# A change to a kernel

A Trainium2 kernel in raw Bass. Each change is traced through the code before it is run; then its result is given, and at the end why.

## The inputs

From the reference program:

~~~python
D_MODEL = 1024
BATCH = 1
SEQ = 1024
DEPTH = 1
HEAD_DIM = 64
N_Q_HEADS = D_MODEL // HEAD_DIM
N_KV_HEADS = 2
GQA_GROUP = N_Q_HEADS // N_KV_HEADS
WINDOW = 128
ATTN_WIDTH = N_Q_HEADS * HEAD_DIM
KV_WIDTH = N_KV_HEADS * HEAD_DIM
N_BUCKETS = 32
MAX_DISTANCE = 128
SGU_WIDTH = D_MODEL
SGU_GROUPS = 8
SGU_GROUP_DIM = SGU_WIDTH // SGU_GROUPS
CHUNK = 128
N_BRANCHES = 2
EPS = 1e-6
NEG_INF = -1e30
SPLITS = (ATTN_WIDTH, KV_WIDTH, KV_WIDTH, ATTN_WIDTH, SGU_WIDTH, SGU_WIDTH, SGU_WIDTH, D_MODEL, D_MODEL)
IN_COLS = 2 * ATTN_WIDTH + 2 * KV_WIDTH + 3 * SGU_WIDTH + N_BRANCHES * D_MODEL
kernel_name = "hybrid_swa_sink_gmlp_gated_block"
_drawn_inputs = setup_inputs
def setup_inputs(seed: int = 0) -> dict:
    key = jax.random.key(seed)
    ks = jax.random.split(key, 16)
    f32 = jnp.float32
    nrm = lambda k, shape, s: jax.random.normal(k, shape, f32) * s
    return {
        "x": nrm(ks[0], (BATCH, SEQ, D_MODEL), 1.0),
        "rel_bias": nrm(ks[1], (N_BUCKETS, N_Q_HEADS), 0.5),
        "pre_norm": 1.0 + nrm(ks[2], (DEPTH, D_MODEL), 0.05),
        "post_norm": 1.0 + nrm(ks[3], (DEPTH, D_MODEL), 0.05),
        "w_in": nrm(ks[4], (DEPTH, D_MODEL, IN_COLS), D_MODEL ** -0.5),
        "sinks": nrm(ks[5], (DEPTH, N_Q_HEADS), 0.5),
        "sgu_ln_g": 1.0 + nrm(ks[6], (DEPTH, SGU_WIDTH), 0.05),
        "sgu_ln_b": nrm(ks[7], (DEPTH, SGU_WIDTH), 0.02),
        "w_spatial": nrm(ks[8], (DEPTH, SGU_GROUPS, CHUNK, CHUNK), CHUNK ** -0.5),
        "b_spatial": 1.0 + nrm(ks[9], (DEPTH, SGU_GROUPS, CHUNK), 0.1),
        "w_branch_a": nrm(ks[10], (DEPTH, ATTN_WIDTH, D_MODEL), ATTN_WIDTH ** -0.5),
        "w_branch_b": nrm(ks[11], (DEPTH, SGU_WIDTH, D_MODEL), SGU_WIDTH ** -0.5),
        "w_out": nrm(ks[12], (DEPTH, D_MODEL, D_MODEL), D_MODEL ** -0.5),
    }
def setup_inputs(seed=0):
    import zlib
    import numpy as np
    out = dict(_drawn_inputs(seed))
    spreads = {}
    factors = {'sinks': 8.0, 'sgu_ln_g': 2.929, 'sgu_ln_b': 7.314}
    for name, (base, spread) in spreads.items():
        noise = np.random.default_rng([zlib.crc32(name.encode()), seed]).standard_normal(out[name].shape)
        drawn = base * np.exp(spread * noise) if base else spread * noise
        out[name] = __import__('jax').numpy.asarray(drawn.astype(out[name].dtype))
    for name, factor in factors.items():
        out[name] = (out[name] * factor).astype(out[name].dtype)
    return out
~~~

## The kernel

This version passes the check below. Parts that the changes do not touch are left out, as marked.

~~~python
import numpy as np
import concourse.bass as bass
from concourse import mybir
from contextlib import ExitStack
P = 128
D_MODEL = 1024
SEQ = 1024
HEAD_DIM = 64
N_HEADS = D_MODEL // HEAD_DIM
N_KV = 2
KT = D_MODEL // P
NT = SEQ // P
HALF = 512
N_BUCKETS = 32
MAX_DISTANCE = 128
WINDOW = 128
EPS = 1e-6
NEG_INF = -1e30
PAIRS = N_HEADS // 2
PAIRS_PER_KV = PAIRS // N_KV
Q_COL = 0
K_COL = Q_COL + D_MODEL
V_COL = K_COL + N_KV * HEAD_DIM
GA_COL = V_COL + N_KV * HEAD_DIM
U_COL = GA_COL + D_MODEL
VB_COL = U_COL + D_MODEL
GB_COL = VB_COL + D_MODEL
MGA_COL = GB_COL + D_MODEL
MGB_COL = MGA_COL + D_MODEL
N_U = NT
N_MB = N_U + 2 * KT
N_KVU = N_MB + 2 * KT
N_ATT = N_KVU + 2
N_YA = N_ATT + 3 * PAIRS
N_OUT = N_YA + KT
BIAS_ROW = 3 * P
# ... lines 37 to 44 left out
    def __init__(self, eng, sem):
        self.eng, self.sem, self.base, self.k = eng, sem, 0, 0
# ... lines 47 to 50 left out
    def at(self, base):
        self.base, self.k = base, 0
def build(nc, x, rel_bias, pre_norm, post_norm, w_in, sinks, sgu_ln_g, sgu_ln_b,
# ... lines 54 to 57 left out
    ACT = mybir.ActivationFunctionType
    ALU = mybir.AluOpType
# ... lines 60 to 63 left out
    mix_d = nc.dram_tensor("mix_d", [KT, P, SEQ], f32)
    acc_d = nc.dram_tensor("acc_d", [KT, P, SEQ], f32)
    sig_d = nc.dram_tensor("sig_d", [KT, P, SEQ], f32)
    bias_d = nc.dram_tensor("bias_d", [N_HEADS, BIAS_ROW], f32)
    skew_d = nc.dram_tensor("skew_d", [N_HEADS, P, BIAS_ROW], f32)
    with ExitStack() as ctx:
        def sb(name, shape, dt=f32, scope=ctx):
            return scope.enter_context(nc.sbuf_tensor(name, shape, dt))
        def sem(name):
            return ctx.enter_context(nc.semaphore(name))
        ht_hi = sb("ht_hi", [P, KT * SEQ], f32r)
        ht_lo = sb("ht_lo", [P, KT * SEQ], f32r)
        g_hi = sb("g_hi", [P, KT * SEQ], f32r)
        g_lo = sb("g_lo", [P, KT * SEQ], f32r)
        raw = [sb(f"raw{b}", [P, 1024]) for b in range(2)]
        w_hi = [sb(f"w_hi{b}", [P, 1024], f32r) for b in range(2)]
        w_lo = [sb(f"w_lo{b}", [P, 1024], f32r) for b in range(2)]
        buf_t = sb("buf_t", [P, SEQ])
        buf_a = sb("buf_a", [P, SEQ])
        buf_b = sb("buf_b", [P, SEQ])
        junk = sb("junk", [P, SEQ], bf16)
        ident = sb("ident", [P, P])
        neg_half = sb("neg_half", [P, 1])
        ssq = sb("ssq", [P, 2])
        msq = sb("msq", [P, 2])
        rstd = sb("rstd", [P, 2])
        bn6 = sb("bn6", [P, 12])
        mean_var = sb("mean_var", [P, 2])
# ... lines 92 to 106 left out
            pre_b = sb("pre_b", [P, D_MODEL], f32, s0)
# ... lines 108 to 113 left out
            ws_hi = sb("ws_hi", [P, KT * P], f32r, s0)
            ws_lo = sb("ws_lo", [P, KT * P], f32r, s0)
# ... lines 116 to 129 left out
        acc = [ctx.enter_context(nc.psum_tensor(f"acc{b}", [P, 1024], f32)) for b in range(2)]
        ps_t = ctx.enter_context(nc.psum_tensor("ps_t", [P, 1024], f32))
        ps_m = ctx.enter_context(nc.psum_tensor("ps_m", [P, 1024], f32))
        ps_s, ps_p = ps_t[:, 0:512], ps_t[:, 512:1024]
        raw_in = [sem(f"raw_in{b}") for b in range(2)]
        hi_done, lo_done = sem("hi_done"), sem("lo_done")
        unit_done = sem("unit_done")
        acc_free = [sem(f"acc_free{b}") for b in range(2)]
        x_in = [sem(f"x_in{b}") for b in range(2)]
        pre_in, ln_in, bs_in, wsp_in = sem("pre_in"), sem("ln_in"), sem("bs_in"), sem("wsp_in")
# ... lines 140 to 144 left out
        hs_hi, hs_lo = sem("hs_hi"), sem("hs_lo")
        ht_in = [sem(f"ht_in{b}") for b in range(2)]
        vb_in = [sem(f"vb_in{b}") for b in range(4)]
        wsh_ok, wsl_ok = sem("wsh_ok"), sem("wsl_ok")
        vg_ok, var_ok, lnr_ok, vn_ok = sem("vg_ok"), sem("var_ok"), sem("lnr_ok"), sem("vn_ok")
        vnh_ok, vnl_ok = sem("vnh_ok"), sem("vnl_ok")
        mix_done, mix_ok = sem("mix_done"), sem("mix_ok")
        mix_out = [sem(f"mix_out{b}") for b in range(2)]
        mix_in, gelu_ok, gate_t_ok, um_ok, prod_ok = sem("mix_in"), sem("gelu_ok"), sem("gate_t_ok"), sem("um_ok"), sem("prod_ok")
        ghi_ok, g_ready = sem("ghi_ok"), sem("g_ready")
# ... lines 155 to 166 left out
        post_in, xr_in = sem("post_in"), [sem(f"xr_in{b}") for b in range(2)]
        mt_hi, mt_lo = sem("mt_hi"), sem("mt_lo")
        osq_ok, oms_ok, ors_ok, y_ok = sem("osq_ok"), sem("oms_ok"), sem("ors_ok"), sem("y_ok")
        y_out = [sem(f"y_out{b}") for b in range(2)]
        dve_own, pool_own, waited = sem("dve_own"), sem("pool_own"), sem("waited")
        block = ctx.enter_context(nc.Block())
        def stand_alone(eng):
            eng.sem_inc(waited, 1)
        def tile(buf, i, n=SEQ):
            return buf[:, bass.ds(i * n, n)]
        def col3(buf, i):
            return buf[:, :].rearrange("p (k s) -> p k s", k=KT)[:, :, bass.ds(i * P, P)]
        def k3(buf):
            return buf[:, :].rearrange("p (k s) -> p k s", k=KT)
        land = (raw[0], raw[1], buf_t, buf_a)
        def half(c, i=0, s=0):
            return c // 2 + (s // 2) * i if s else c // 2
        @block.sync
        def _(sp):
            def load_raw(n, b, src, col):
                sp.wait_ge(hi_done, n - 1)
                stand_alone(sp)
                sp.wait_ge(lo_done, n - 1)
                stand_alone(sp)
                sp.dma_start(raw[b][:, :].rearrange("p (k c) -> p k c", c=P),
                             src[:, :, bass.ds(col, P)]).then_inc(raw_in[b], 16)
            def load_x(t, b):
                sp.dma_start(x_b[b][:, :], x[0, bass.ds(t * P, P), :]).then_inc(x_in[b], 16)
            def load_vb(k):
                if k >= 4:
                    sp.wait_ge(hi_done, k - 3)
                    sp.wait_ge(lo_done, k - 3)
                sp.dma_start(land[k % 4][:, :], w_in_t[:, k, VB_COL:VB_COL + D_MODEL]).then_inc(vb_in[k % 4], 16)
            def copy_h(t, b):
                sp.wait_ge(hs_lo, t + 1)
                stand_alone(sp)
                for src, dst in ((w_hi[b], ht_hi), (w_lo[b], ht_lo)):
                    sp.dma_start(col3(dst, t).bitcast(f32), k3(src).bitcast(f32)).then_inc(ht_in[b], 16)
            load_x(0, 0)
            load_vb(0)
            sp.dma_start(pre_b[:, :], pre_norm[0:1, :].to_broadcast([P, D_MODEL])).then_inc(pre_in, 16)
            load_vb(1)
            sp.dma_start(buf_b[:, :].rearrange("p (g s) -> p g s", g=KT),
                         w_spatial[0].rearrange("g t s -> t g s")).then_inc(wsp_in, 16)
# ... lines 211 to 225 left out
            def next_x(t, b):
                sp.wait_ge(tr_done, t)
                load_x(t, b)
                copy_h(t - 2, b)
            next_x(2, 0)
            next_x(3, 1)
            load_raw(N_U, 0, w_in_t, U_COL)
            load_raw(N_U + 1, 1, w_in_t, GB_COL)
            with sp.Fori(2, NT // 2) as i:
                for b in range(2):
# ... lines 236 to 286 left out
            for s in range(8):
                r, hf, kk = N_OUT + s, s // 4, s % 4
                sp.wait_ge(hi_done, r - 1)
                sp.wait_ge(lo_done, r - 1)
                sp.dma_start(raw[r % 2][:, :].rearrange("p (k c) -> p k c", k=2),
                             w_out_t[:, 2 * kk:2 * kk + 2, hf * HALF:(hf + 1) * HALF]).then_inc(raw_in[r % 2], 16)
            sp.wait_ge(acc_free[1], N_OUT // 2)
            sp.dma_start(buf_t[:, :], post_norm[0:1, :].to_broadcast([P, D_MODEL])).then_inc(post_in, 16)
            def load_res(t, b):
                sp.dma_start(x_r[b][:, :], x[0, bass.ds(t * P, P), :]).then_inc(xr_in[b], 16)
            def store(t, b):
                sp.wait_ge(y_ok, t + 1)
                sp.dma_start(out[0, bass.ds(t * P, P), :], (buf_a, buf_b)[b][:, :]).then_inc(y_out[b], 16)
            load_res(0, 0)
            load_res(1, 1)
            with sp.Fori(0, NT // 2 - 1) as i:
                for b in range(2):
                    store(2 * i + b, b)
                    load_res(2 * i + b + 2, b)
            store(NT - 2, 0)
            store(NT - 1, 1)
            for b in range(2):
                sp.wait_ge(y_out[b], 16 * NT // 2)
        @block.tensor
        def _(pe):
            def products(b, lh, ll, rh, rl):
                ops = []
                for k in range(KT):
# ... lines 315 to 320 left out
            def run(ops):
                last = None
                for o, l, r, a, z in ops:
                    last = nc.tensor.matmul(o, l, r, start=a, stop=z, skip_group_check=True)
                return last
            def start_unit(n, hn, b):
                pe.wait_ge(lo_done, n + 1)
                pe.wait_ge(acc_free[b], hn)
            def unit(n, hn, b, rh, rl):
                start_unit(n, hn, b)
                run(products(b, w_hi[b], w_lo[b], rh, rl)).then_inc(unit_done, 1)
            def transpose_h(t, b):
                pe.wait_ge(h_ok, t + 1)
                for k in range(KT):
                    last = nc.tensor.transpose(ps_t[:, k * P:(k + 1) * P], x_b[b][:, k * P:(k + 1) * P], ident[:, :])
                last.then_inc(tr_done, 1)
            def mix(t):
                pe.wait_ge(vnl_ok, t + 1)
                for g in range(KT):
                    c = slice(g * P, (g + 1) * P)
                    nc.tensor.matmul(ps_m[:, c], vn_hi[:, c], ws_hi[:, c], start=True, stop=False, skip_group_check=True)
                    nc.tensor.matmul(ps_m[:, c], vn_hi[:, c], ws_lo[:, c], start=False, stop=False, skip_group_check=True)
                    last = nc.tensor.matmul(ps_m[:, c], vn_lo[:, c], ws_hi[:, c], start=False, stop=True, skip_group_check=True)
                last.then_inc(mix_done, 1)
            def vb_unit(t, b, more=True):
                pe.wait_ge(hs_lo, t + 1)
                ops = products(b, w_hi[b], w_lo[b], g_hi, g_lo)
                if more:
                    run(ops[:20])
                    transpose_h(t + 1, 1 - b)
                    ops = ops[20:]
                run(ops).then_inc(unit_done, 1)
            pe.wait_ge(const_ok, 1)
            transpose_h(0, 0)
            pe.wait_ge(wsp_ok, 1)
            pe.wait_ge(hs_lo, 1)
            for g in range(KT):
                c = slice(g * P, (g + 1) * P)
                last = nc.tensor.transpose(ps_t[:, c], buf_b[:, c], ident[:, :])
            last.then_inc(tr_done, 1)
            ops = products(0, w_hi[0], w_lo[0], g_hi, g_lo)
            for k in range(KT):
                pe.wait_ge(lo_done, k + 1)
                last = run(ops[6 * k:6 * k + 6])
                if k == KT - 2:
                    pe.wait_ge(wsl_ok, 1)
                    transpose_h(1, 1)
            last.then_inc(unit_done, 1)
            with pe.Fori(0, NT // 2 - 1) as i:
                for b in (1, 0):
                    t = 2 * i + 2 - b
                    vb_unit(t, b)
                    mix(t - 1)
            vb_unit(NT - 1, 1, more=False)
            mix(NT - 2)
            for b in range(2):
                pe.wait_ge(ht_in[b], 16 * NT)
            unit(N_U, half(N_U), 0, ht_hi, ht_lo)
            mix(NT - 1)
            unit(N_U + 1, half(N_U), 1, ht_hi, ht_lo)
            with pe.Fori(1, KT) as g:
                for b in range(2):
                    unit(N_U + b + 2 * g, half(N_U, g, 2), b, ht_hi, ht_lo)
            with pe.Fori(0, KT) as j:
                unit(N_MB + 2 * j, half(N_MB, j, 2), 0, ht_hi, ht_lo)
                pe.wait_ge(g_ready, KT)
                unit(N_MB + 1 + 2 * j, half(N_MB, j, 2), 1, g_hi, g_lo)
            unit(N_KVU, half(N_KVU), 0, ht_hi, ht_lo)
# ... lines 389 to 395 left out
            def pair(kv, p, i, c, r, final=False):
# ... lines 397 to 436 left out
                def start_ya(j):
                    start_unit(N_YA + j, half(N_YA), j)
                    if j == 0:
                        pe.wait_ge(g_ready, 2 * KT - 1)
# ... lines 441 to 443 left out
                          (lambda: start_unit(n0 + 2, half(c + 2, i, 6), r), ops_m, True)]
                if final:
                    ya = [products(j, w_hi[j], w_lo[j], g_hi, g_lo) for j in range(2)]
                    beside += [(lambda: start_ya(0), ya[0][:-6], False), (lambda: start_ya(1), ya[1][:-6], False)]
                else:
                    beside.append((lambda: start_unit(n0 + 3, half(c + 3, i, 6), 1 - r), ops_a, True))
                at = [18 + 12 * k for k in range(11)]
                m = 0
                for start, ops, ends in beside:
                    start()
                    for n, op in enumerate(ops):
                        if m in at:
                            k = at.index(m)
# ... lines 457 to 463 left out
                        m += 1
                    if ends:
                        last.then_inc(unit_done, 1)
                if final:
                    pe.wait_ge(g_ready, 2 * KT)
                    for j in range(2):
                        run(ya[j][-6:]).then_inc(unit_done, 1)
            pe.wait_ge(klo_ok, 1)
            with pe.Fori(0, PAIRS_PER_KV // 2) as i:
                for r in range(2):
# ... lines 474 to 479 left out
            with pe.Fori(1, KT // 2) as i:
                for b in range(2):
                    unit(N_YA + b + 2 * i, half(N_YA, i, 2), b, g_hi, g_lo)
            def out_half(t, b, hf, first=False):
                rh, rl = ((wo_hi, wo_lo) if hf == 0 else (g_hi[:, 0:KT * HALF], g_hi[:, KT * HALF:2 * KT * HALF]))
                for k in range(KT):
                    if first and k % 2 == 0:
                        pe.wait_ge(lo_done, N_OUT + 4 * hf + k // 2 + 1)
                    if first and hf == 0 and k == KT - 1:
                        pe.wait_ge(mt_hi, 2)
                        pe.wait_ge(mt_lo, 2)
                    for l, r, kind in ((w_hi[b], rh, 0), (w_hi[b], rl, 1), (w_lo[b], rh, 2)):
                        last = nc.tensor.matmul(acc[b][:, hf * HALF:(hf + 1) * HALF], l[:, k * P:(k + 1) * P],
                                                r[:, k * HALF:(k + 1) * HALF], start=(k == 0 and kind == 0),
                                                stop=(k == KT - 1 and kind == 2), skip_group_check=True)
                return last
            def out_start(t, i, b):
                pe.wait_ge(mt_hi, t + 2)
                pe.wait_ge(mt_lo, t + 2)
                pe.wait_ge(acc_free[b], half(N_OUT, i, 2))
            pe.wait_ge(mt_hi, 1)
            pe.wait_ge(mt_lo, 1)
            pe.wait_ge(acc_free[0], half(N_OUT))
            out_half(0, 0, 0, True)
            out_start(1, 0, 1)
            out_half(1, 1, 0)
            out_half(0, 0, 1, True).then_inc(unit_done, 1)
            out_half(1, 1, 1).then_inc(unit_done, 1)
            with pe.Fori(1, NT // 2) as i:
                for b in range(2):
                    out_start(2 * i + b, i, b)
                    out_half(2 * i + b, b, 0)
                    out_half(2 * i + b, b, 1).then_inc(unit_done, 1)
        @block.scalar
        def _(act):
            def split_hi(n, hn, b, dst=None):
                act.wait_ge(raw_in[b], 16 * (hn + 1 - N_U // 2))
                act.wait_ge(unit_done, n - 1)
                nc.scalar.activation(w_hi[b][:, :] if dst is None else dst, raw[b][:, :], ACT.Copy).then_inc(hi_done, 1)
            def vb_hi(k):
                act.wait_ge(vb_in[k % 4], 16 * (k // 4 + 1))
                nc.scalar.activation(tile(g_hi, k), land[k % 4][:, :], ACT.Copy).then_inc(hi_done, 1)
            def square_x(t, ht, b):
                act.wait_ge(x_in[b], 16 * (ht + 1))
                nc.scalar.activation(junk[:, :], x_b[b][:, :], ACT.Square, accum_out=ssq[:, b:b + 1]).then_inc(ssq_ok, 1)
            def h_hi(t, n_tr, b):
                act.wait_ge(tr_done, n_tr)
                nc.scalar.activation(w_hi[b][:, :], ps_t[:, :], ACT.Copy).then_inc(hs_hi, 1)
            def gelu_v(t, b):
                act.wait_ge(unit_done, t + 1)
                nc.scalar.activation(buf_a[:, :], acc[b][:, :], ACT.Gelu).then_inc(acc_free[b], 1)
            def vn_split(t):
                act.wait_ge(vn_ok, t + 1)
                nc.scalar.activation(vn_hi[:, :], buf_a[:, :], ACT.Copy).then_inc(vnh_ok, 1)
            for b in range(2):
                act.sem_inc(mix_out[b], 16)
            act.sem_inc(spill_out, 16)
            square_x(0, 0, 0)
            vb_hi(0)
            h_hi(0, 1, 0)
            vb_hi(1)
            act.wait_ge(tr_done, 2)
            nc.scalar.activation(ws_hi[:, :], ps_t[:, :], ACT.Copy).then_inc(wsh_ok, 1)
            vb_hi(2)
            vb_hi(3)
            square_x(1, 0, 1)
            for k in range(4, KT):
                vb_hi(k)
            h_hi(1, 3, 1)
            act.wait_ge(lo_done, KT)
            gelu_v(0, 0)
            with act.Fori(0, NT // 2 - 1) as i:
                for b in (1, 0):
# ... lines 553 to 686 left out
            def split_out(s):
                r = N_OUT + s
                act.wait_ge(raw_in[r % 2], 16 * (r // 2 + 1 - N_U // 2))
                if s >= 4:
                    act.wait_ge(unit_done, N_OUT)
                nc.scalar.activation(tile(wo_hi if s < 4 else g_hi, s % 4), raw[r % 2][:, :], ACT.Copy).then_inc(hi_done, 1)
            def tile_hi(t, b, k0=0, k1=KT):
                act.wait_ge(unit_done, N_OUT + t - 1)
                nc.scalar.activation(w_hi[b][:, k0 * P:k1 * P].rearrange("p (k s) -> p k s", k=k1 - k0),
                                     ht_hi[:, :].bitcast(f32).rearrange("p (k s) -> p k s", k=KT)[:, k0:k1, bass.ds(t * P, P)],
                                     ACT.Copy).then_inc(mt_hi, 1)
# ... lines 698 to 703 left out
            split_out(3)
            act.wait_ge(mhi_ok, KT - 1)
            tile_hi(0, 0, 0, KT - 1)
            merged_hi(KT - 1)
            def square_out(t, b):
                if isinstance(t, int):
                    act.wait_ge(osq_ok, t)
                else:
                    act.wait_ge(mt_hi, t + 3)
                act.wait_ge(unit_done, N_OUT + t + 1)
                nc.scalar.activation(junk[:, :], acc[b][:, :], ACT.Square, accum_out=ssq[:, b:b + 1]).then_inc(osq_ok, 1)
            act.wait_ge(mhi_ok, KT)
            tile_hi(0, 0, KT - 1, KT)
            tile_hi(1, 1)
            for s in range(4, 8):
                split_out(s)
            with act.Fori(0, NT // 2 - 1) as i:
                for b in range(2):
                    square_out(2 * i + b, b)
                    tile_hi(2 * i + b + 2, b)
            square_out(NT - 2, 0)
            square_out(NT - 1, 1)
        @block.gpsimd
        def _(pool):
            def split_lo(n, b):
                pool.wait_ge(hi_done, n + 1)
                nc.gpsimd.tensor_tensor(w_lo[b][:, :], raw[b][:, :], w_hi[b][:, :].bitcast(f32), ALU.subtract).then_inc(lo_done, 1)
            def split_lo_to(n, b, dst, hi):
                pool.wait_ge(hi_done, n + 1)
# ... lines 733 to 747 left out
            rsqrt_h(0, 0)
            pool.wait_ge(wsp_in, 16)
            nc.gpsimd.affine_select(out=buf_b[:, :].rearrange("p (g s) -> p g s", g=KT),
                                    in_=buf_b[:, :].rearrange("p (g s) -> p g s", g=KT), compare_op=ALU.is_ge, fill=0.0,
                                    base=0, pattern=[[0, KT], [-1, P]], channel_multiplier=1).then_inc(wsp_ok, 1)
            rsqrt_h(1, 1)
            with pool.Fori(0, NT // 2 - 1) as i:
                for b in (1, 0):
                    t = 2 * i + 2 - b
                    rsqrt_h(t + 1, 1 - b)
# ... lines 758 to 811 left out
            def split_out(s):
                r = N_OUT + s
                if s < 4:
                    split_lo_to(r, r % 2, tile(wo_lo, s), tile(wo_hi, s))
                else:
                    split_lo_to(r, r % 2, tile(g_hi, s), tile(g_hi, s - 4))
            for s in range(4):
                split_out(s)
            def rsqrt_out(t, b):
                pool.wait_ge(oms_ok, t + 1)
                nc.gpsimd.tensor_tensor(rstd[:, b:b + 1], msq[:, b:b + 1], neg_half[:, :], ALU.pow).then_inc(ors_ok, 1)
            for s in range(4, 8):
                split_out(s)
            with pool.Fori(0, NT // 2) as i:
                for b in range(2):
                    rsqrt_out(2 * i + b, b)
        @block.vector
        def _(dve):
            own = Chain(dve, dve_own)
            def mean_sq(t, b):
                dve.wait_ge(ssq_ok, t + 1)
                nc.vector.tensor_scalar(msq[:, b:b + 1], ssq[:, b:b + 1], 1.0 / D_MODEL, EPS, ALU.mult, ALU.add).then_inc(msq_ok, 1)
            def norm_h(t, b):
                dve.wait_ge(rstd_ok, t + 1)
                nc.vector.scalar_tensor_tensor(out=x_b[b][:, :], in0=x_b[b][:, :], scalar=rstd[:, b:b + 1],
                                               in1=pre_b[:, :], op0=ALU.mult, op1=ALU.mult).then_inc(h_ok, 1)
            def h_lo(t, b):
                dve.wait_ge(hs_hi, t + 1)
                nc.vector.tensor_tensor(w_lo[b][:, :], ps_t[:, :], w_hi[b][:, :].bitcast(f32), ALU.subtract).then_inc(hs_lo, 1)
            def mix_read(t, ht, b):
                dve.wait_ge(mix_done, t + 1)
                dve.wait_ge(mix_out[b], 16 * (ht + 1))
                nc.vector.tensor_tensor(mix_b[b][:, :], ps_m[:, :], bs_b[:, :], ALU.add).then_inc(mix_ok, 1)
            def layer_norm(t, ht, b):
# ... lines 846 to 855 left out
                own.link(nc.vector.tensor_tensor(buf_a[:, :], buf_a[:, :], lng_b[:, :], ALU.mult))
                nc.vector.tensor_tensor(buf_a[:, :], buf_a[:, :], lnb_b[:, :], ALU.add).then_inc(vn_ok, 1)
            LN_LINKS = 4
            def vb_lo(k):
                dve.wait_ge(hi_done, k + 1)
                nc.vector.tensor_tensor(tile(g_lo, k), land[k % 4][:, :], tile(g_hi, k).bitcast(f32), ALU.subtract).then_inc(lo_done, 1)
            mean_sq(0, 0)
            dve.wait_ge(pre_in, 16)
            norm_h(0, 0)
            vb_lo(0)
            h_lo(0, 0)
            vb_lo(1)
            dve.wait_ge(wsh_ok, 1)
            nc.vector.tensor_tensor(ws_lo[:, :], ps_t[:, :], ws_hi[:, :].bitcast(f32), ALU.subtract).then_inc(wsl_ok, 1)
            vb_lo(2)
            vb_lo(3)
            mean_sq(1, 1)
            norm_h(1, 1)
            for k in range(4, KT):
                vb_lo(k)
            h_lo(1, 1)
            dve.wait_ge(ln_in, 32)
            dve.wait_ge(bs_in, 16)
            with dve.Fori(0, NT // 2 - 1) as i:
                own.at(2 * LN_LINKS * i)
                for b in (1, 0):
                    t = 2 * i + 2 - b
                    mean_sq(t + 1, 1 - b)
                    norm_h(t + 1, 1 - b)
                    layer_norm(t - 1, i, 1 - b)
                    h_lo(t + 1, 1 - b)
                    mix_read(t - 1, i, 1 - b)
            own.at(LN_LINKS * (NT - 2))
            layer_norm(NT - 2, NT // 2 - 1, 0)
            mix_read(NT - 2, NT // 2 - 1, 0)
            layer_norm(NT - 1, NT // 2 - 1, 1)
            mix_read(NT - 1, NT // 2 - 1, 1)
            with dve.Fori(0, KT) as g:
                dve.wait_ge(acc_free[0], half(N_U + 2, g, 2))
                dve.wait_ge(mix_in, 16 * (g + 1))
                nc.vector.tensor_tensor(buf_a[:, :], buf_a[:, :], buf_b[:, :], ALU.mult).then_inc(um_ok, 1)
                dve.wait_ge(gate_t_ok, g + 1)
                nc.vector.scalar_tensor_tensor(out=buf_t[:, :], in0=buf_t[:, :], scalar=1.0, in1=acc[1][:, :],
# ... lines 899 to 996 left out
            def tile_lo(t, b, k0=0, k1=KT):
                dve.wait_ge(unit_done, N_OUT + t - 1)
                nc.vector.tensor_copy(w_lo[b][:, k0 * P:k1 * P].rearrange("p (k s) -> p k s", k=k1 - k0),
                                      ht_lo[:, :].bitcast(f32).rearrange("p (k s) -> p k s", k=KT)[:, k0:k1, bass.ds(t * P, P)]
                                      ).then_inc(mt_lo, 1)
# ... lines 1002 to 1014 left out
            merge(KT - 2, KT // 2 - 1, 0)
            dve.wait_ge(g_ready, 3 * KT - 1)
            tile_lo(0, 0, 0, KT - 1)
            merge(KT - 1, KT // 2 - 1, 1)
            dve.wait_ge(g_ready, 3 * KT)
            tile_lo(0, 0, KT - 1, KT)
            tile_lo(1, 1)
            dve.wait_ge(post_in, 16)
            def out_tile(t, b, ht, first):
                y = (buf_a, buf_b)[b]
                dve.wait_ge(osq_ok, t + 1)
                nc.vector.tensor_scalar(msq[:, b:b + 1], ssq[:, b:b + 1], 1.0 / D_MODEL, EPS, ALU.mult, ALU.add).then_inc(oms_ok, 1)
                if not first:
                    dve.wait_ge(y_out[b], 16 * ht)
                dve.wait_ge(ors_ok, t + 1)
                nc.vector.scalar_tensor_tensor(out=y[:, :], in0=acc[b][:, :], scalar=rstd[:, b:b + 1], in1=buf_t[:, :],
                                               op0=ALU.mult, op1=ALU.mult).then_inc(acc_free[b], 1)
                dve.wait_ge(acc_free[b], N_OUT // 2 + 1 + ht)
                dve.wait_ge(xr_in[b], 16 * (ht + 1))
                nc.vector.tensor_tensor(y[:, :], y[:, :], x_r[b][:, :], ALU.add).then_inc(y_ok, 1)
            out_tile(0, 0, 0, True)
            tile_lo(2, 0)
            out_tile(1, 1, 0, True)
            tile_lo(3, 1)
            with dve.Fori(1, NT // 2 - 1) as i:
                for b in range(2):
                    out_tile(2 * i + b, b, i, False)
                    tile_lo(2 * i + b + 2, b)
            for b in range(2):
                out_tile(NT - 2 + b, b, NT // 2 - 1, False)
INPUTS = ("x", "rel_bias", "pre_norm", "post_norm", "w_in", "sinks", "sgu_ln_g", "sgu_ln_b", "w_spatial",
          "b_spatial", "w_branch_a", "w_branch_b", "w_out")
def kernel(**inputs):
# ... lines 1048 to 1051 left out
    for name in INPUTS:
        a = np.ascontiguousarray(inputs[name])
        arrays["in_" + name] = a
        args.append(nc.dram_tensor("in_" + name, a.shape, mybir.dt.from_np(a.dtype), kind="ExternalInput").ap())
    args.append(nc.dram_tensor("out", inputs["x"].shape, mybir.dt.float32, kind="ExternalOutput").ap())
# ... lines 1057 to 1060 left out
~~~

## The check

Each version is built for the chip and then run in the instruction-level simulator with its race detector on. The run must end, and the outputs must be finite and agree with the reference within bounds. A version can fail by a data race, a semaphore race, a deadlock, NaN or inf, wrong values, a read of memory that it has not written, or a refusal by the build. The simulator fills memory that was never written with NaN and refuses most reads of bytes that still belong to an earlier tile. The race detector takes semaphore waits and drains, with what follows from them, as order. Queue order serves between TensorE's matmuls and transposes, except in the row-tile case below; on another engine it does not order a compute instruction's write after an earlier compute instruction's read, whatever the distance. It also counts as data races, when nothing orders them, two engines on one PSUM bank and 32-partition quadrant, reads included; two matmuls from different row tiles of one tiling mode into one bank and quadrant; and two Pool instructions in which different Q7 cores both read or both write the same 16 partitions, the cores being counted from each operand's start partition. A wait on an engine's compute instruction covers its earlier compute instructions. Most reads of SBUF or PSUM bytes last written under another tensor's name are refused, padding included.

## Change 1, to the kernel above

~~~diff
--- before.py
+++ after.py
@@ -85,6 +85,7 @@
         ident = sb("ident", [P, P])
         neg_half = sb("neg_half", [P, 1])
         ssq = sb("ssq", [P, 2])
+        ssq_h = sb("ssq_h", [P, 2])
         msq = sb("msq", [P, 2])
         rstd = sb("rstd", [P, 2])
         bn6 = sb("bn6", [P, 12])
@@ -145,6 +146,7 @@
         hs_hi, hs_lo = sem("hs_hi"), sem("hs_lo")
         ht_in = [sem(f"ht_in{b}") for b in range(2)]
         vb_in = [sem(f"vb_in{b}") for b in range(4)]
+        vb_lo_dve, vb_lo_pool = sem("vb_lo_dve"), sem("vb_lo_pool")
         wsh_ok, wsl_ok = sem("wsh_ok"), sem("wsl_ok")
         vg_ok, var_ok, lnr_ok, vn_ok = sem("vg_ok"), sem("var_ok"), sem("lnr_ok"), sem("vn_ok")
         vnh_ok, vnl_ok = sem("vnh_ok"), sem("vnl_ok")
@@ -168,6 +170,7 @@
         mt_hi, mt_lo = sem("mt_hi"), sem("mt_lo")
         osq_ok, oms_ok, ors_ok, y_ok = sem("osq_ok"), sem("oms_ok"), sem("ors_ok"), sem("y_ok")
         y_out = [sem(f"y_out{b}") for b in range(2)]
+        wo_lo_dve, half_done, yw_ok, ssum_ok = sem("wo_lo_dve"), sem("half_done"), sem("yw_ok"), sem("ssum_ok")
         dve_own, pool_own, waited = sem("dve_own"), sem("pool_own"), sem("waited")
         block = ctx.enter_context(nc.Block())
         def stand_alone(eng):
@@ -179,6 +182,18 @@
         def k3(buf):
             return buf[:, :].rearrange("p (k s) -> p k s", k=KT)
         land = (raw[0], raw[1], buf_t, buf_a)
+        vb_by_pool = (2, 4, 6)
+        vb_by_dve = tuple(k for k in range(KT) if k not in vb_by_pool)
+        def wait_wo(eng, s):
+            if s in (5, 7):
+                eng.wait_ge(wo_lo_dve, 1 if s == 5 else 2)
+            else:
+                eng.wait_ge(lo_done, N_OUT + (s if s < 5 else 5) + 1)
+        def wait_vb_lo(eng, k):
+            if k in vb_by_pool:
+                eng.wait_ge(vb_lo_pool, vb_by_pool.index(k) + 1)
+            else:
+                eng.wait_ge(vb_lo_dve, vb_by_dve.index(k) + 1)
         def half(c, i=0, s=0):
             return c // 2 + (s // 2) * i if s else c // 2
         @block.sync
@@ -194,8 +209,7 @@
                 sp.dma_start(x_b[b][:, :], x[0, bass.ds(t * P, P), :]).then_inc(x_in[b], 16)
             def load_vb(k):
                 if k >= 4:
-                    sp.wait_ge(hi_done, k - 3)
-                    sp.wait_ge(lo_done, k - 3)
+                    wait_vb_lo(sp, k - 4)
                 sp.dma_start(land[k % 4][:, :], w_in_t[:, k, VB_COL:VB_COL + D_MODEL]).then_inc(vb_in[k % 4], 16)
             def copy_h(t, b):
                 sp.wait_ge(hs_lo, t + 1)
@@ -203,8 +217,8 @@
                 for src, dst in ((w_hi[b], ht_hi), (w_lo[b], ht_lo)):
                     sp.dma_start(col3(dst, t).bitcast(f32), k3(src).bitcast(f32)).then_inc(ht_in[b], 16)
             load_x(0, 0)
+            sp.dma_start(pre_b[:, :], pre_norm[0:1, :].to_broadcast([P, D_MODEL])).then_inc(pre_in, 16)
             load_vb(0)
-            sp.dma_start(pre_b[:, :], pre_norm[0:1, :].to_broadcast([P, D_MODEL])).then_inc(pre_in, 16)
             load_vb(1)
             sp.dma_start(buf_b[:, :].rearrange("p (g s) -> p g s", g=KT),
                          w_spatial[0].rearrange("g t s -> t g s")).then_inc(wsp_in, 16)
@@ -229,6 +243,8 @@
                 copy_h(t - 2, b)
             next_x(2, 0)
             next_x(3, 1)
+            wait_vb_lo(sp, 4)
+            wait_vb_lo(sp, 5)
             load_raw(N_U, 0, w_in_t, U_COL)
             load_raw(N_U + 1, 1, w_in_t, GB_COL)
             with sp.Fori(2, NT // 2) as i:
@@ -287,7 +303,10 @@
             for s in range(8):
                 r, hf, kk = N_OUT + s, s // 4, s % 4
                 sp.wait_ge(hi_done, r - 1)
-                sp.wait_ge(lo_done, r - 1)
+                if s < 2:
+                    sp.wait_ge(lo_done, r - 1)
+                else:
+                    wait_wo(sp, s - 2)
                 sp.dma_start(raw[r % 2][:, :].rearrange("p (k c) -> p k c", k=2),
                              w_out_t[:, 2 * kk:2 * kk + 2, hf * HALF:(hf + 1) * HALF]).then_inc(raw_in[r % 2], 16)
             sp.wait_ge(acc_free[1], N_OUT // 2)
@@ -297,6 +316,11 @@
             def store(t, b):
                 sp.wait_ge(y_ok, t + 1)
                 sp.dma_start(out[0, bass.ds(t * P, P), :], (buf_a, buf_b)[b][:, :]).then_inc(y_out[b], 16)
+            def store_last():
+                for hf in range(2):
+                    sp.wait_ge(y_ok, NT + hf)
+                    cols = slice(hf * HALF, (hf + 1) * HALF)
+                    sp.dma_start(out[0, SEQ - P:SEQ, cols], buf_b[:, cols]).then_inc(y_out[1], 16)
             load_res(0, 0)
             load_res(1, 1)
             with sp.Fori(0, NT // 2 - 1) as i:
@@ -304,9 +328,9 @@
                     store(2 * i + b, b)
                     load_res(2 * i + b + 2, b)
             store(NT - 2, 0)
-            store(NT - 1, 1)
-            for b in range(2):
-                sp.wait_ge(y_out[b], 16 * NT // 2)
+            store_last()
+            sp.wait_ge(y_out[0], 16 * NT // 2)
+            sp.wait_ge(y_out[1], 16 * (NT // 2 + 1))
         @block.tensor
         def _(pe):
             def products(b, lh, ll, rh, rl):
@@ -336,48 +360,56 @@
                 last.then_inc(tr_done, 1)
             def mix(t):
                 pe.wait_ge(vnl_ok, t + 1)
+                if not (isinstance(t, int) and t == 0):
+                    pe.wait_ge(mix_ok, t)
                 for g in range(KT):
                     c = slice(g * P, (g + 1) * P)
                     nc.tensor.matmul(ps_m[:, c], vn_hi[:, c], ws_hi[:, c], start=True, stop=False, skip_group_check=True)
                     nc.tensor.matmul(ps_m[:, c], vn_hi[:, c], ws_lo[:, c], start=False, stop=False, skip_group_check=True)
                     last = nc.tensor.matmul(ps_m[:, c], vn_lo[:, c], ws_hi[:, c], start=False, stop=True, skip_group_check=True)
                 last.then_inc(mix_done, 1)
-            def vb_unit(t, b, more=True):
+            def vb_unit(t, b, mixes=True, more=True):
                 pe.wait_ge(hs_lo, t + 1)
                 ops = products(b, w_hi[b], w_lo[b], g_hi, g_lo)
+                run(ops[:12])
+                if mixes:
+                    mix(t - 2)
+                run(ops[12:22])
                 if more:
-                    run(ops[:20])
                     transpose_h(t + 1, 1 - b)
-                    ops = ops[20:]
-                run(ops).then_inc(unit_done, 1)
+                run(ops[22:]).then_inc(unit_done, 1)
+            def unit_with_mix(n, b, t):
+                start_unit(n, half(n), b)
+                ops = products(b, w_hi[b], w_lo[b], ht_hi, ht_lo)
+                run(ops[:12])
+                mix(t)
+                run(ops[12:]).then_inc(unit_done, 1)
             pe.wait_ge(const_ok, 1)
             transpose_h(0, 0)
             pe.wait_ge(wsp_ok, 1)
-            pe.wait_ge(hs_lo, 1)
             for g in range(KT):
                 c = slice(g * P, (g + 1) * P)
-                last = nc.tensor.transpose(ps_t[:, c], buf_b[:, c], ident[:, :])
+                last = nc.tensor.transpose(ps_m[:, c], buf_b[:, c], ident[:, :])
             last.then_inc(tr_done, 1)
+            pe.wait_ge(hs_lo, 1)
             ops = products(0, w_hi[0], w_lo[0], g_hi, g_lo)
             for k in range(KT):
-                pe.wait_ge(lo_done, k + 1)
+                wait_vb_lo(pe, k)
                 last = run(ops[6 * k:6 * k + 6])
-                if k == KT - 2:
-                    pe.wait_ge(wsl_ok, 1)
+                if k == 2:
                     transpose_h(1, 1)
             last.then_inc(unit_done, 1)
-            with pe.Fori(0, NT // 2 - 1) as i:
+            pe.wait_ge(wsl_ok, 1)
+            vb_unit(1, 1, mixes=False)
+            vb_unit(2, 0)
+            with pe.Fori(1, NT // 2 - 1) as i:
                 for b in (1, 0):
-                    t = 2 * i + 2 - b
-                    vb_unit(t, b)
-                    mix(t - 1)
+                    vb_unit(2 * i + 2 - b, b)
             vb_unit(NT - 1, 1, more=False)
-            mix(NT - 2)
             for b in range(2):
                 pe.wait_ge(ht_in[b], 16 * NT)
-            unit(N_U, half(N_U), 0, ht_hi, ht_lo)
-            mix(NT - 1)
-            unit(N_U + 1, half(N_U), 1, ht_hi, ht_lo)
+            unit_with_mix(N_U, 0, NT - 2)
+            unit_with_mix(N_U + 1, 1, NT - 1)
             with pe.Fori(1, KT) as g:
                 for b in range(2):
                     unit(N_U + b + 2 * g, half(N_U, g, 2), b, ht_hi, ht_lo)
@@ -444,13 +476,15 @@
                           (lambda: start_unit(n0 + 2, half(c + 2, i, 6), r), ops_m, True)]
                 if final:
                     ya = [products(j, w_hi[j], w_lo[j], g_hi, g_lo) for j in range(2)]
-                    beside += [(lambda: start_ya(0), ya[0][:-6], False), (lambda: start_ya(1), ya[1][:-6], False)]
+                    beside += [(lambda: start_ya(0), ya[0][:-6], False), (lambda: start_ya(1), ya[1][:24], False),
+                               (lambda: pe.wait_ge(g_ready, 2 * KT), ya[0][-6:], True), (None, ya[1][24:], True)]
                 else:
                     beside.append((lambda: start_unit(n0 + 3, half(c + 3, i, 6), 1 - r), ops_a, True))
                 at = [18 + 12 * k for k in range(11)]
                 m = 0
                 for start, ops, ends in beside:
-                    start()
+                    if start:
+                        start()
                     for n, op in enumerate(ops):
                         if m in at:
                             k = at.index(m)
@@ -464,10 +498,6 @@
                         m += 1
                     if ends:
                         last.then_inc(unit_done, 1)
-                if final:
-                    pe.wait_ge(g_ready, 2 * KT)
-                    for j in range(2):
-                        run(ya[j][-6:]).then_inc(unit_done, 1)
             pe.wait_ge(klo_ok, 1)
             with pe.Fori(0, PAIRS_PER_KV // 2) as i:
                 for r in range(2):
@@ -480,36 +510,42 @@
             with pe.Fori(1, KT // 2) as i:
                 for b in range(2):
                     unit(N_YA + b + 2 * i, half(N_YA, i, 2), b, g_hi, g_lo)
-            def out_half(t, b, hf, first=False):
+            def out_half(t, b, hf, ks=range(KT), first=False):
                 rh, rl = ((wo_hi, wo_lo) if hf == 0 else (g_hi[:, 0:KT * HALF], g_hi[:, KT * HALF:2 * KT * HALF]))
-                for k in range(KT):
+                for k in ks:
                     if first and k % 2 == 0:
-                        pe.wait_ge(lo_done, N_OUT + 4 * hf + k // 2 + 1)
-                    if first and hf == 0 and k == KT - 1:
-                        pe.wait_ge(mt_hi, 2)
-                        pe.wait_ge(mt_lo, 2)
+                        wait_wo(pe, 4 * hf + k // 2)
                     for l, r, kind in ((w_hi[b], rh, 0), (w_hi[b], rl, 1), (w_lo[b], rh, 2)):
                         last = nc.tensor.matmul(acc[b][:, hf * HALF:(hf + 1) * HALF], l[:, k * P:(k + 1) * P],
                                                 r[:, k * HALF:(k + 1) * HALF], start=(k == 0 and kind == 0),
                                                 stop=(k == KT - 1 and kind == 2), skip_group_check=True)
                 return last
-            def out_start(t, i, b):
-                pe.wait_ge(mt_hi, t + 2)
-                pe.wait_ge(mt_lo, t + 2)
-                pe.wait_ge(acc_free[b], half(N_OUT, i, 2))
-            pe.wait_ge(mt_hi, 1)
-            pe.wait_ge(mt_lo, 1)
-            pe.wait_ge(acc_free[0], half(N_OUT))
-            out_half(0, 0, 0, True)
-            out_start(1, 0, 1)
-            out_half(1, 1, 0)
-            out_half(0, 0, 1, True).then_inc(unit_done, 1)
+            def out_start(n_copies, ht, b):
+                pe.wait_ge(mt_hi, n_copies)
+                pe.wait_ge(mt_lo, n_copies)
+                pe.wait_ge(acc_free[b], half(N_OUT, ht, 2))
+            out_start(1, 0, 0)
+            out_half(0, 0, 0, range(KT - 1), first=True)
+            out_start(2, 0, 1)
+            out_half(1, 1, 0, range(KT - 1))
+            for b in range(2):
+                pe.wait_ge(mt_hi, 3 + b)
+                pe.wait_ge(mt_lo, 3 + b)
+                out_half(b, b, 0, (KT - 1,))
+            out_half(0, 0, 1, first=True).then_inc(unit_done, 1)
             out_half(1, 1, 1).then_inc(unit_done, 1)
-            with pe.Fori(1, NT // 2) as i:
-                for b in range(2):
-                    out_start(2 * i + b, i, b)
+            with pe.Fori(1, NT // 2 - 1) as i:
+                for b in range(2):
+                    out_start(2 * i + b + 3, i, b)
                     out_half(2 * i + b, b, 0)
                     out_half(2 * i + b, b, 1).then_inc(unit_done, 1)
+            for b in range(2):
+                t = NT - 2 + b
+                out_start(t + 3, NT // 2 - 1, b)
+                last = out_half(t, b, 0)
+                if b:
+                    last.then_inc(half_done, 1)
+                out_half(t, b, 1).then_inc(unit_done, 1)
         @block.scalar
         def _(act):
             def split_hi(n, hn, b, dst=None):
@@ -534,19 +570,20 @@
             for b in range(2):
                 act.sem_inc(mix_out[b], 16)
             act.sem_inc(spill_out, 16)
+            act.sem_inc(lo_done, N_U)
             square_x(0, 0, 0)
             vb_hi(0)
+            vb_hi(1)
+            vb_hi(2)
             h_hi(0, 1, 0)
-            vb_hi(1)
+            vb_hi(3)
             act.wait_ge(tr_done, 2)
-            nc.scalar.activation(ws_hi[:, :], ps_t[:, :], ACT.Copy).then_inc(wsh_ok, 1)
-            vb_hi(2)
-            vb_hi(3)
+            nc.scalar.activation(ws_hi[:, :], ps_m[:, :], ACT.Copy).then_inc(wsh_ok, 1)
             square_x(1, 0, 1)
             for k in range(4, KT):
                 vb_hi(k)
             h_hi(1, 3, 1)
-            act.wait_ge(lo_done, KT)
+            wait_vb_lo(act, KT - 1)
             gelu_v(0, 0)
             with act.Fori(0, NT // 2 - 1) as i:
                 for b in (1, 0):
@@ -704,25 +741,33 @@
             split_out(3)
             act.wait_ge(mhi_ok, KT - 1)
             tile_hi(0, 0, 0, KT - 1)
+            tile_hi(1, 1, 0, KT - 1)
             merged_hi(KT - 1)
-            def square_out(t, b):
-                if isinstance(t, int):
-                    act.wait_ge(osq_ok, t)
-                else:
-                    act.wait_ge(mt_hi, t + 3)
-                act.wait_ge(unit_done, N_OUT + t + 1)
-                nc.scalar.activation(junk[:, :], acc[b][:, :], ACT.Square, accum_out=ssq[:, b:b + 1]).then_inc(osq_ok, 1)
+            def square_out(t, b, cols=slice(0, D_MODEL), acc_to=None):
+                nc.scalar.activation(junk[:, cols], acc[b][:, cols], ACT.Square,
+                                     accum_out=ssq[:, b:b + 1] if acc_to is None else acc_to).then_inc(osq_ok, 1)
             act.wait_ge(mhi_ok, KT)
             tile_hi(0, 0, KT - 1, KT)
-            tile_hi(1, 1)
+            tile_hi(1, 1, KT - 1, KT)
             for s in range(4, 8):
                 split_out(s)
             with act.Fori(0, NT // 2 - 1) as i:
                 for b in range(2):
-                    square_out(2 * i + b, b)
-                    tile_hi(2 * i + b + 2, b)
+                    t = 2 * i + b
+                    act.wait_ge(mt_hi, t + 4)
+                    act.wait_ge(unit_done, N_OUT + t + 1)
+                    square_out(t, b)
+                    tile_hi(t + 2, b)
+            act.wait_ge(osq_ok, NT - 2)
+            act.wait_ge(unit_done, N_OUT + NT - 1)
             square_out(NT - 2, 0)
-            square_out(NT - 1, 1)
+            for hf in range(2):
+                act.wait_ge(osq_ok, NT - 1 + hf)
+                if hf == 0:
+                    act.wait_ge(half_done, 1)
+                else:
+                    act.wait_ge(unit_done, N_OUT + NT)
+                square_out(NT - 1, 1, slice(hf * HALF, (hf + 1) * HALF), ssq_h[:, hf:hf + 1])
         @block.gpsimd
         def _(pool):
             def split_lo(n, b):
@@ -750,7 +795,13 @@
             nc.gpsimd.affine_select(out=buf_b[:, :].rearrange("p (g s) -> p g s", g=KT),
                                     in_=buf_b[:, :].rearrange("p (g s) -> p g s", g=KT), compare_op=ALU.is_ge, fill=0.0,
                                     base=0, pattern=[[0, KT], [-1, P]], channel_multiplier=1).then_inc(wsp_ok, 1)
+            def vb_lo(k):
+                pool.wait_ge(hi_done, k + 1)
+                nc.gpsimd.tensor_tensor(tile(g_lo, k), land[k % 4][:, :], tile(g_hi, k).bitcast(f32), ALU.subtract).then_inc(vb_lo_pool, 1)
+            vb_lo(vb_by_pool[0])
             rsqrt_h(1, 1)
+            for k in vb_by_pool[1:]:
+                vb_lo(k)
             with pool.Fori(0, NT // 2 - 1) as i:
                 for b in (1, 0):
                     t = 2 * i + 2 - b
@@ -820,7 +871,7 @@
             def rsqrt_out(t, b):
                 pool.wait_ge(oms_ok, t + 1)
                 nc.gpsimd.tensor_tensor(rstd[:, b:b + 1], msq[:, b:b + 1], neg_half[:, :], ALU.pow).then_inc(ors_ok, 1)
-            for s in range(4, 8):
+            for s in (4, 6):
                 split_out(s)
             with pool.Fori(0, NT // 2) as i:
                 for b in range(2):
@@ -858,37 +909,41 @@
             LN_LINKS = 4
             def vb_lo(k):
                 dve.wait_ge(hi_done, k + 1)
-                nc.vector.tensor_tensor(tile(g_lo, k), land[k % 4][:, :], tile(g_hi, k).bitcast(f32), ALU.subtract).then_inc(lo_done, 1)
+                nc.vector.tensor_tensor(tile(g_lo, k), land[k % 4][:, :], tile(g_hi, k).bitcast(f32), ALU.subtract).then_inc(vb_lo_dve, 1)
+            def step(t, ht, b, mixes=True):
+                mean_sq(t + 1, 1 - b)
+                norm_h(t + 1, 1 - b)
+                layer_norm(t - 1, ht, 1 - b)
+                if mixes:
+                    mix_read(t - 2, ht - b, b)
+                h_lo(t + 1, 1 - b)
             mean_sq(0, 0)
             dve.wait_ge(pre_in, 16)
             norm_h(0, 0)
             vb_lo(0)
+            vb_lo(1)
             h_lo(0, 0)
-            vb_lo(1)
+            vb_lo(3)
             dve.wait_ge(wsh_ok, 1)
-            nc.vector.tensor_tensor(ws_lo[:, :], ps_t[:, :], ws_hi[:, :].bitcast(f32), ALU.subtract).then_inc(wsl_ok, 1)
-            vb_lo(2)
-            vb_lo(3)
+            nc.vector.tensor_tensor(ws_lo[:, :], ps_m[:, :], ws_hi[:, :].bitcast(f32), ALU.subtract).then_inc(wsl_ok, 1)
             mean_sq(1, 1)
             norm_h(1, 1)
-            for k in range(4, KT):
-                vb_lo(k)
+            vb_lo(5)
+            vb_lo(7)
             h_lo(1, 1)
             dve.wait_ge(ln_in, 32)
             dve.wait_ge(bs_in, 16)
-            with dve.Fori(0, NT // 2 - 1) as i:
+            step(1, 0, 1, mixes=False)
+            step(2, 0, 0)
+            with dve.Fori(1, NT // 2 - 1) as i:
                 own.at(2 * LN_LINKS * i)
                 for b in (1, 0):
-                    t = 2 * i + 2 - b
-                    mean_sq(t + 1, 1 - b)
-                    norm_h(t + 1, 1 - b)
-                    layer_norm(t - 1, i, 1 - b)
-                    h_lo(t + 1, 1 - b)
-                    mix_read(t - 1, i, 1 - b)
+                    step(2 * i + 2 - b, i, b)
             own.at(LN_LINKS * (NT - 2))
             layer_norm(NT - 2, NT // 2 - 1, 0)
+            mix_read(NT - 3, NT // 2 - 2, 1)
+            layer_norm(NT - 1, NT // 2 - 1, 1)
             mix_read(NT - 2, NT // 2 - 1, 0)
-            layer_norm(NT - 1, NT // 2 - 1, 1)
             mix_read(NT - 1, NT // 2 - 1, 1)
             with dve.Fori(0, KT) as g:
                 dve.wait_ge(acc_free[0], half(N_U + 2, g, 2))
@@ -1015,23 +1070,33 @@
             merge(KT - 2, KT // 2 - 1, 0)
             dve.wait_ge(g_ready, 3 * KT - 1)
             tile_lo(0, 0, 0, KT - 1)
+            tile_lo(1, 1, 0, KT - 1)
             merge(KT - 1, KT // 2 - 1, 1)
             dve.wait_ge(g_ready, 3 * KT)
-            tile_lo(0, 0, KT - 1, KT)
-            tile_lo(1, 1)
+            for b in range(2):
+                tile_lo(b, b, KT - 1, KT)
+            for s in (5, 7):
+                dve.wait_ge(hi_done, N_OUT + s + 1)
+                nc.vector.tensor_tensor(tile(g_hi, s), raw[1][:, :], tile(g_hi, s - 4).bitcast(f32), ALU.subtract).then_inc(wo_lo_dve, 1)
             dve.wait_ge(post_in, 16)
+            ys = (buf_a, buf_b)
+            def weigh(b, cols=slice(0, D_MODEL)):
+                return nc.vector.tensor_tensor(ys[b][:, cols], acc[b][:, cols], buf_t[:, cols], ALU.mult).then_inc(yw_ok, 1)
+            def mean_sq_out(b):
+                nc.vector.tensor_scalar(msq[:, b:b + 1], ssq[:, b:b + 1], 1.0 / D_MODEL, EPS, ALU.mult, ALU.add).then_inc(oms_ok, 1)
+            def norm_out(b, cols=slice(0, D_MODEL)):
+                nc.vector.scalar_tensor_tensor(out=ys[b][:, cols], in0=ys[b][:, cols], scalar=rstd[:, b:b + 1],
+                                               in1=x_r[b][:, cols], op0=ALU.mult, op1=ALU.add).then_inc(y_ok, 1)
             def out_tile(t, b, ht, first):
-                y = (buf_a, buf_b)[b]
-                dve.wait_ge(osq_ok, t + 1)
-                nc.vector.tensor_scalar(msq[:, b:b + 1], ssq[:, b:b + 1], 1.0 / D_MODEL, EPS, ALU.mult, ALU.add).then_inc(oms_ok, 1)
                 if not first:
                     dve.wait_ge(y_out[b], 16 * ht)
-                dve.wait_ge(ors_ok, t + 1)
-                nc.vector.scalar_tensor_tensor(out=y[:, :], in0=acc[b][:, :], scalar=rstd[:, b:b + 1], in1=buf_t[:, :],
-                                               op0=ALU.mult, op1=ALU.mult).then_inc(acc_free[b], 1)
+                dve.wait_ge(osq_ok, t + 1)
+                mean_sq_out(b)
+                nc.vector.tensor_tensor(ys[b][:, :], acc[b][:, :], buf_t[:, :], ALU.mult).then_inc(acc_free[b], 1)
                 dve.wait_ge(acc_free[b], N_OUT // 2 + 1 + ht)
                 dve.wait_ge(xr_in[b], 16 * (ht + 1))
-                nc.vector.tensor_tensor(y[:, :], y[:, :], x_r[b][:, :], ALU.add).then_inc(y_ok, 1)
+                dve.wait_ge(ors_ok, t + 1)
+                norm_out(b)
             out_tile(0, 0, 0, True)
             tile_lo(2, 0)
             out_tile(1, 1, 0, True)
@@ -1040,8 +1105,20 @@
                 for b in range(2):
                     out_tile(2 * i + b, b, i, False)
                     tile_lo(2 * i + b + 2, b)
-            for b in range(2):
-                out_tile(NT - 2 + b, b, NT // 2 - 1, False)
+            out_tile(NT - 2, 0, NT // 2 - 1, False)
+            dve.wait_ge(y_out[1], 16 * (NT // 2 - 1))
+            dve.wait_ge(osq_ok, NT)
+            weigh(1, slice(0, HALF))
+            dve.wait_ge(osq_ok, NT + 1)
+            nc.vector.tensor_tensor(ssq[:, 1:2], ssq_h[:, 0:1], ssq_h[:, 1:2], ALU.add).then_inc(ssum_ok, 1)
+            dve.wait_ge(ssum_ok, 1)
+            mean_sq_out(1)
+            weigh(1, slice(HALF, D_MODEL))
+            dve.wait_ge(yw_ok, 2)
+            dve.wait_ge(xr_in[1], 16 * NT // 2)
+            dve.wait_ge(ors_ok, NT)
+            for hf in range(2):
+                norm_out(1, slice(hf * HALF, (hf + 1) * HALF))
 INPUTS = ("x", "rel_bias", "pre_norm", "post_norm", "w_in", "sinks", "sgu_ln_g", "sgu_ln_b", "w_spatial",
           "b_spatial", "w_branch_a", "w_branch_b", "w_out")
 def kernel(**inputs):
~~~

### Trace

1. Hunks in order.
 - SBUF `ssq_h` [P,2] is new, and so are semaphores `vb_lo_dve`, `vb_lo_pool`, `wo_lo_dve`, `half_done`, `yw_ok`, `ssum_ok`. The helpers `wait_wo` and `wait_vb_lo` are new.
 - sync: `load_vb`, the raw loads before N_U, and the out-weight loads wait on split counters. `pre_b` loads earlier. `store_last` stores in halves on `y_out[1]`.
 - tensor: `mix` waits on `mix_ok` and moves inside the next unit. The w_spatial transposes go to `ps_m`. The final pair's ya products are reordered. The out phase takes k=7 late and signals `half_done`.
 - scalar: `act.sem_inc(lo_done, N_U)`, a new start order, `tile_hi(1,1)` split, the last square in halves.
 - gpsimd: `vb_lo` for 2, 4, 6. Out splits 4 and 6 only.
 - vector: `vb_lo` for 0, 1, 3, 5, 7. `step` puts `mix_read(t-2)` after `layer_norm(t-1)`. Out splits 5 and 7. The out tile is weighed first and normalised after.

2. Do the `lo_done` totals still hold? N_U=8, N_MB=24, N_KVU=40, N_ATT=42, N_YA=66, N_OUT=74. ACT adds 8 at the start. Pool's first later increment waits `hi_done` 9, which follows the `sem_inc` on ACT. Out splits 0-3 give 78, split 4 gives 79 and split 6 gives 80. `wait_wo(4)` asks 79 and `wait_wo(6)` asks 80, while 5 and 7 ask `wo_lo_dve` 1 and 2. The counts agree.

3. Can the N_U raw loads overwrite bytes being read? `raw[0]` last held k=4 and `wait_vb_lo(sp, 4)` asks `vb_lo_pool` 2. `raw[1]` held k=5 and asks `vb_lo_dve` 4. Each lo split waits `hi_done`, so the ACT reads are covered too.

4. Start-up: `tr_done` is 1 for x0, 2 for w_spatial in `ps_m`, 3 for `transpose_h(1,1)`. The last overwrites `ps_t` after `hs_lo` 1, so both readers of x0 are done. `ps_m` is next written by mix(0), after `pe.wait_ge(wsl_ok, 1)`, and `wsl_ok` follows `wsh_ok`. `transpose_h(1,1)` at k=2 needs `h_ok` 2. DVE reaches `norm_h(1,1)` after `vb_lo(3)` and ws_lo, and Pool reaches `rsqrt_h(1,1)` after `vb_lo(2)`. None of these needs PE beyond k=2, so no cycle shows.

5. Does `ps_m` stay safe across mixes? mix(t) asks `mix_ok` t, so read t-1 has finished. mix(0) is the integer case. Trips: t=2 mix(0), t=3 mix(1), t=7 mix(5), then mix(6) in unit 8 and mix(7) in unit 9. DVE reads 0 at t=2, 1 at t=3 with ht 0, 4 at t=6 with ht 2, then 5, 6, 7 in the tail. The PSUM side is ordered.

6. What now orders `vn_hi`? There is one buffer. `mix` reads `vn_hi[:, c]`. `vn_split(t)` is printed whole: `act.wait_ge(vn_ok, t + 1)` and then a write of `vn_hi[:, :]`. Overwriting for t is safe only when mix(t-1) has finished reading. Before the change DVE ran `layer_norm(t-1)`, `h_lo`, `mix_read(t-1)`, then `layer_norm(t)`. So `vn_ok` t+1 followed `mix_done` t, and the read was covered.

7. After the change `layer_norm(t-1)` comes before `mix_read(t-2)`. In the loop, vn_split(t-1) could still be covered if the hidden ACT body puts `h_hi(t+1)` first, as `tr_done` from `transpose_h(t+1)` follows mix(t-2) on PE. That order is in omitted lines, so the loop alone does not settle it.

8. The tail has no further transpose. Take t=6. `layer_norm(6)` needs gelu 6, which needs `unit_done` 7 from `vb_unit(6)`; that unit holds mix(4). The preceding DVE work is mix_read(4) and h_lo(7), satisfied by `transpose_h(7)` in the same unit. mix(5) sits in `vb_unit(7)`. DVE's `mix_read(NT - 3, ...)` comes after `layer_norm(NT - 2, ...)`. So `vn_ok` 7 can arrive with mix(5) unfinished.

9. Take t=7. `layer_norm(7)` needs gelu 7 and so `unit_done` 8. DVE has then read mix 5. mix(6) is in `unit_with_mix(N_U, 0, NT - 2)`, after `unit_done` 8 and after the `ht_in` and `lo_done` waits. DVE's `mix_read(NT - 2, ...)` now follows `layer_norm(NT - 1, ...)`. `vn_split(7)` may write `vn_hi` while mix(6) reads it, or before mix(6) starts. The new `mix_ok` wait holds PE only against DVE reads of `ps_m`; it does not hold ACT. The Trainium skill's overview page says engines run in parallel and only semaphores order them. The ACT tail, `spill_mix` and `vn_low` are omitted, and a mix wait there could cover this; no printed line does.

10. Final pair: ya[0] runs 42 products, ya[1] 24, then `g_ready` 2*KT, the last 6 of ya[0] and the last 24 of ya[1]. That makes 48 each and two `unit_done` increments. The interleave point m=138 still exists. Only disjoint accumulators are interleaved.

11. Out phase: mt counts are 1 and 2 for k 0-6 of tiles 0 and 1, and 3 and 4 for k=7. Tile t≥2 is count t+3, as `out_start` asks. `tile_hi(1,1,0,7)` waits `unit_done` 74, which the last ya unit supplies before its merge. DVE's out splits 5 and 7 use `raw[1]` after `hi_done` 80 and 82; load 7 waits `wo_lo_dve` 1, already given by split 5. No cycle.

12. Last tile: `half_done` releases `acc[1]` bank 0 while PE writes bank 1, and columns 0-511 fill exactly one 2 KiB bank. `osq_ok` runs 7, 8, 9. DVE weighs the first half at 8, while ACT squares the other bank. `ssq_h` is written by both squares before `osq_ok` 9, and `ssum_ok` covers the sum. The old `ssq[1]` read of tile 5 is covered by DVE's wait on `acc_free[1]`.

13. Writing `ys` before `ors_ok`: `osq_ok` 1 implies `unit_done` 75, whose PE waits include `lo_done` 80 and `mt_lo` 4, so Pool and DVE users of the buffers have finished. `y_ok` reaches 9 and `y_out[1]` reaches 48+32=80, matching the final wait.

14. Weighing: counts, PSUM banks and the out phase close. The open fault is the lost order between mix(t-1) reading `vn_hi` and `vn_split(t)` writing it, plainest at tiles 6 and 7. The detector should report it before any value comparison. A deadlock through the omitted `spill_mix` placement is the second possibility. The forecast is a data race on `vn_hi`.

Verdict before the run: it fails with a data race (chance of passing: 24 in 100).

### Result

The version passed the check.

## Why change 1 passed

A near version failed with a data race:

~~~text
PsumBankConflict: PSUM bank conflict (core 0): Activation READ(acc0) and the earlier DVE READ(acc0) both use PSUM bank 0, partitions 0-31, and nothing orders them: the earlier instruction is DVE instruction #851 and engine Activation is only synchronized with DVE instructions through #850.
Prior Instruction I-6087 : DVE TensorTensor wait:S[unit_done]>=75 out=[dt.float32@buf_a_set:[[1024, 128], [1, 1024]]] in=[dt.float32@acc0_set:[[1024, 128], [1, 1024]], dt.float32@buf_t_set:[[1024, 128], [1, 1024]]] op=AluOpType.mult  update:S[acc_free0]++1
[cut]
~~~

From that version to this one:

~~~diff
--- before.py
+++ after.py
@@ -537,5 +537,4 @@
             with pe.Fori(1, NT // 2 - 1) as i:
                 for b in range(2):
-                    pe.wait_ge(osq_ok, 2 * i + b - 1)
                     out_start(2 * i + b + 3, i, b)
                     out_half(2 * i + b, b, 0)
@@ -543,5 +542,4 @@
             for b in range(2):
                 t = NT - 2 + b
-                pe.wait_ge(osq_ok, t - 1)
                 out_start(t + 3, NT // 2 - 1, b)
                 last = out_half(t, b, 0)
@@ -1093,8 +1091,7 @@
                 if not first:
                     dve.wait_ge(y_out[b], 16 * ht)
-                dve.wait_ge(unit_done, N_OUT + t + 1)
-                nc.vector.tensor_tensor(ys[b][:, :], acc[b][:, :], buf_t[:, :], ALU.mult).then_inc(acc_free[b], 1)
                 dve.wait_ge(osq_ok, t + 1)
                 mean_sq_out(b)
+                nc.vector.tensor_tensor(ys[b][:, :], acc[b][:, :], buf_t[:, :], ALU.mult).then_inc(acc_free[b], 1)
                 dve.wait_ge(acc_free[b], N_OUT // 2 + 1 + ht)
                 dve.wait_ge(xr_in[b], 16 * (ht + 1))
@@ -1111,12 +1108,11 @@
             out_tile(NT - 2, 0, NT // 2 - 1, False)
             dve.wait_ge(y_out[1], 16 * (NT // 2 - 1))
-            dve.wait_ge(half_done, 1)
+            dve.wait_ge(osq_ok, NT)
             weigh(1, slice(0, HALF))
-            dve.wait_ge(unit_done, N_OUT + NT)
-            weigh(1, slice(HALF, D_MODEL))
             dve.wait_ge(osq_ok, NT + 1)
             nc.vector.tensor_tensor(ssq[:, 1:2], ssq_h[:, 0:1], ssq_h[:, 1:2], ALU.add).then_inc(ssum_ok, 1)
             dve.wait_ge(ssum_ok, 1)
             mean_sq_out(1)
+            weigh(1, slice(HALF, D_MODEL))
             dve.wait_ge(yw_ok, 2)
             dve.wait_ge(xr_in[1], 16 * NT // 2)
~~~

The easiest place to break is the output tail, where ACT and DVE both read `acc[b]`. `square_out` reads it for the sum of squares, and `out_tile` now multiplies it by `buf_t` before `rstd` is ready. In `out_tile`, `dve.wait_ge(osq_ok, t + 1)` puts that DVE read after the square.

The near version waited only on `dve.wait_ge(unit_done, N_OUT + t + 1)`. For tile 0 that is 75, exactly the wait in the message for I-6087, which reads `acc0` and writes `buf_a`. ACT's square of tile 0 waits on the same value, so the two reads of bank 0, partitions 0-31, were unordered.

The last tile follows the same rule. `osq_ok` is 7 after tile 6, 8 after the first half and 9 after the second. `weigh` of columns 0-511 waits for 8, while ACT may square the other bank; the second half waits for 9.

The removed PE waits on `osq_ok` are not needed, because `acc_free` now follows the square.

The deciding rule, that two engines' reads of one bank and quadrant conflict, comes from the check, the message and the Trainium skill's PSUM page, which measured ScalarE-read with VectorE-read errors.

On a chip. No chip run of this version is shown, and a pass in the simulator leaves that open.

The trace in hindsight. Step 14 and the verdict went wrong in the conclusion. Steps 6 and 7 are right, and steps 8 and 9 are right as far as the printed lines go: no printed wait puts `vn_split(7)` after mix(6). The trace then turned "no printed line does" into a forecast of a race, although the ACT tail it named as able to cover this is omitted and the change leaves that part untouched. The pass shows that the checker found no race there; which line orders it is not printed.

The place that decided the near version was only half visited. Step 12 checked the last tile's first half against ACT's square, but neither it nor step 13 tested the ordinary `acc[b]` read against that square; step 13 looked only at the write to `ys`. The printed `dve.wait_ge(osq_ok, t + 1)` before the multiply closes it. The counts in steps 11 to 13 recount correctly: 80 and 82 for `hi_done`, 9 for `y_ok`, 80 for `y_out[1]`.

To carry over. When a read of a PSUM accumulator is moved ahead of a result that used to delay it, check that it still waits for the other engine's read of the same bank and quadrant; the matmul's completion semaphore alone leaves the two readers unordered.
